# Attention output projection started before the sub-norm finishes, and mid-layer modulation tiles streamed through the first-stage buffer

A Trainium2 kernel in raw Bass, reviewed for correctness before it was run.

## The reference

~~~python
import math
import jax, jax.numpy as jnp
from jax import lax
import numpy as np
D_MODEL = 1024
BATCH = 1
SEQ = 512
DEPTH = 2
GRID_W = 64
CTX_LEN = 256
HEAD_DIM = 64
A_HEADS = D_MODEL // 128
A_KV_HEADS = A_HEADS // 4
A_GROUP = A_HEADS // A_KV_HEADS
B_HEADS = D_MODEL // 256
B_VDIM = 2 * HEAD_DIM
A_WIDTH = A_HEADS * HEAD_DIM
B_WIDTH = B_HEADS * B_VDIM
D_MIX = A_WIDTH + B_WIDTH
A_Q = A_HEADS * HEAD_DIM
A_KV = A_KV_HEADS * HEAD_DIM
B_QK = B_HEADS * 2 * HEAD_DIM
B_V = B_HEADS * B_VDIM
COL_SIZES = (A_Q, A_KV, A_KV, B_QK, B_QK, B_V)
D_IN = sum(COL_SIZES)
D_FF = ((8 * D_MODEL // 3 + 127) // 128) * 128
CONV_W = 3
Q_BLOCK = 128
ROPE_THETA = 10000.0
EPS = 1e-6
kernel_name = "hybrid_gqa_diffattn_convffn_dit"
def rmsnorm(x, g):
    xf = x.astype(jnp.float32)
    y = xf * lax.rsqrt(jnp.mean(xf * xf, axis=-1, keepdims=True) + EPS)
    return y.astype(x.dtype) * g
def modulate(h, shift, scale):
    return h * (1 + scale) + shift
def axial_rope_tables(rows, dtype):
    row = jnp.repeat(jnp.arange(rows, dtype=jnp.float32), GRID_W)
    col = jnp.tile(jnp.arange(GRID_W, dtype=jnp.float32), rows)
    quarter = HEAD_DIM // 4
    inv_freq = ROPE_THETA ** (-jnp.arange(quarter, dtype=jnp.float32) / quarter)
    ang_r = row[:, None] * inv_freq[None, :]
    ang_c = col[:, None] * inv_freq[None, :]
    cos = jnp.concatenate([jnp.cos(ang_r), jnp.cos(ang_r), jnp.cos(ang_c), jnp.cos(ang_c)], axis=-1)
    sin = jnp.concatenate([jnp.sin(ang_r), jnp.sin(ang_r), jnp.sin(ang_c), jnp.sin(ang_c)], axis=-1)
    return cos.astype(dtype), sin.astype(dtype)
def apply_rope(x, cos, sin):
    x1, x2, x3, x4 = jnp.split(x, 4, axis=-1)
    rot = jnp.concatenate([-x2, x1, -x4, x3], axis=-1)
    return x * cos + rot * sin
def split_cols(p):
    idx = np.cumsum(COL_SIZES)[:-1].tolist()
    return jnp.split(p, idx, axis=-1)
def gqa_heads(aq, ak, av, g_q, g_k):
    b, n, _ = aq.shape
    q = rmsnorm(aq.reshape(b, n, A_KV_HEADS, A_GROUP, HEAD_DIM), g_q).transpose(0, 2, 3, 1, 4)
    k = rmsnorm(ak.reshape(b, n, A_KV_HEADS, HEAD_DIM), g_k).transpose(0, 2, 1, 3)
    v = av.reshape(b, n, A_KV_HEADS, HEAD_DIM).transpose(0, 2, 1, 3)
    return q, k, v
def diff_heads(bq, bk, bv):
    b, n, _ = bq.shape
    q = bq.reshape(b, n, B_HEADS, 2, HEAD_DIM).transpose(0, 2, 3, 1, 4)
    k = bk.reshape(b, n, B_HEADS, 2, HEAD_DIM).transpose(0, 2, 3, 1, 4)
    v = bv.reshape(b, n, B_HEADS, B_VDIM).transpose(0, 2, 1, 3)
    return q, k, v
def gqa_attend(q, k, v):
    s = jnp.einsum('bkgqd,bknd->bkgqn', q, k) * (HEAD_DIM ** -0.5)
    p = jax.nn.softmax(s.astype(jnp.float32), axis=-1).astype(v.dtype)
    return jnp.einsum('bkgqn,bknd->bkgqd', p, v)
def diff_attend(q, k, v, lam):
    s = jnp.einsum('bhjqd,bhjnd->bhjqn', q, k) * (HEAD_DIM ** -0.5)
    p = jax.nn.softmax(s.astype(jnp.float32), axis=-1)
    a = (p[:, :, 0] - lam * p[:, :, 1]).astype(v.dtype)
    return jnp.einsum('bhqn,bhnv->bhqv', a, v)
def over_query_blocks(fn, q, q_axis, out_axis):
    n = q.shape[q_axis]
    nb = n // Q_BLOCK
    qb = q.reshape(q.shape[:q_axis] + (nb, Q_BLOCK) + q.shape[q_axis + 1:])
    qb = jnp.moveaxis(qb, q_axis, 0)
    ob = lax.map(fn, qb)
    ob = jnp.moveaxis(ob, 0, out_axis)
    return ob.reshape(ob.shape[:out_axis] + (n,) + ob.shape[out_axis + 2:])
def merge_heads(a_out, b_out, g_sub, lam_init):
    b, _, _, n, _ = a_out.shape
    a = a_out.transpose(0, 3, 1, 2, 4).reshape(b, n, A_WIDTH)
    bo = rmsnorm(b_out, g_sub) * (1.0 - lam_init)
    bo = bo.transpose(0, 2, 1, 3).reshape(b, n, B_WIDTH)
    return jnp.concatenate([a, bo], axis=-1)
def conv_ffn(h, w_up, conv_w, conv_b, w_down):
    u = h @ w_up
    u = lax.conv_general_dilated(u, conv_w[:, None, :], window_strides=(1,),
                                 padding=((CONV_W // 2, CONV_W // 2),),
                                 dimension_numbers=('NWC', 'WIO', 'NWC'),
                                 feature_group_count=u.shape[-1]) + conv_b
    g, v = jnp.split(u, 2, axis=-1)
    return (jax.nn.silu(g) * v) @ w_down
def setup_inputs(seed: int = 0) -> dict:
    key = jax.random.key(seed)
    ks = jax.random.split(key, 24)
    f32 = jnp.float32
    nrm = lambda k, shape, s: jax.random.normal(k, shape, f32) * s
    return {
        "x": nrm(ks[0], (BATCH, SEQ, D_MODEL), 1.0),
        "c": nrm(ks[1], (BATCH, D_MODEL), 1.0),
        "ctx": nrm(ks[2], (BATCH, CTX_LEN, D_MODEL), 1.0),
        "c_ctx": nrm(ks[3], (D_MODEL,), 1.0),
        "w_ada": nrm(ks[4], (DEPTH, D_MODEL, 6 * D_MODEL), 0.3 * D_MODEL ** -0.5),
        "b_ada": nrm(ks[5], (DEPTH, 6 * D_MODEL), 0.02),
        "g_attn": 1.0 + nrm(ks[6], (DEPTH, D_MODEL), 0.02),
        "w_in": nrm(ks[7], (DEPTH, D_MODEL, D_IN), D_MODEL ** -0.5),
        "g_qa": 1.0 + nrm(ks[8], (DEPTH, HEAD_DIM), 0.02),
        "g_ka": 1.0 + nrm(ks[9], (DEPTH, HEAD_DIM), 0.02),
        "lam_q1": nrm(ks[10], (DEPTH, HEAD_DIM), 0.1),
        "lam_k1": nrm(ks[11], (DEPTH, HEAD_DIM), 0.1),
        "lam_q2": nrm(ks[12], (DEPTH, HEAD_DIM), 0.1),
        "lam_k2": nrm(ks[13], (DEPTH, HEAD_DIM), 0.1),
        "g_sub": 1.0 + nrm(ks[14], (DEPTH, B_VDIM), 0.02),
        "w_o": nrm(ks[15], (DEPTH, D_MIX, D_MODEL), D_MIX ** -0.5),
        "g_ffn": 1.0 + nrm(ks[16], (DEPTH, D_MODEL), 0.02),
        "w_up": nrm(ks[17], (DEPTH, D_MODEL, 2 * D_FF), D_MODEL ** -0.5),
        "conv_w": nrm(ks[18], (DEPTH, CONV_W, 2 * D_FF), CONV_W ** -0.5),
        "conv_b": nrm(ks[19], (DEPTH, 2 * D_FF), 0.02),
        "w_down": nrm(ks[20], (DEPTH, D_FF, D_MODEL), D_FF ** -0.5),
        "g_final": 1.0 + nrm(ks[21], (D_MODEL,), 0.02),
    }
def reference(x, c, ctx, c_ctx, w_ada, b_ada, g_attn, w_in, g_qa, g_ka,
              lam_q1, lam_k1, lam_q2, lam_k2, g_sub, w_o, g_ffn,
              w_up, conv_w, conv_b, w_down, g_final):
    n = x.shape[1]
    rows = n // GRID_W
    cos, sin = axial_rope_tables(rows, x.dtype)
    f32 = jnp.float32
    x_lat, x_ctx = x, ctx
    for l in range(DEPTH):
        last = l == DEPTH - 1
        lam_init = 0.8 - 0.6 * math.exp(-0.3 * l)
        mod_x = (jax.nn.silu(c) @ w_ada[l] + b_ada[l])[:, None, :]
        mod_c = (jax.nn.silu(c_ctx) @ w_ada[l] + b_ada[l])[None, None, :]
        sh1x, sc1x, g1x, sh2x, sc2x, g2x = jnp.split(mod_x, 6, axis=-1)
        sh1c, sc1c, g1c, sh2c, sc2c, g2c = jnp.split(mod_c, 6, axis=-1)
        hx = modulate(rmsnorm(x_lat, g_attn[l]), sh1x, sc1x)
        hc = modulate(rmsnorm(x_ctx, g_attn[l]), sh1c, sc1c)
        aqx, akx, avx, bqx, bkx, bvx = split_cols(hx @ w_in[l])
        aqc, akc, avc, bqc, bkc, bvc = split_cols(hc @ w_in[l])
        qx, kx, vx = gqa_heads(aqx, akx, avx, g_qa[l], g_ka[l])
        qx, kx = apply_rope(qx, cos, sin), apply_rope(kx, cos, sin)
        qc, kc, vc = gqa_heads(aqc, akc, avc, g_qa[l], g_ka[l])
        k_all = jnp.concatenate([kc, kx], axis=2)
        v_all = jnp.concatenate([vc, vx], axis=2)
        a_out_x = over_query_blocks(lambda qb: gqa_attend(qb, k_all, v_all), qx, 3, 3)
        lam = (jnp.exp(jnp.sum(lam_q1[l].astype(f32) * lam_k1[l].astype(f32)))
               - jnp.exp(jnp.sum(lam_q2[l].astype(f32) * lam_k2[l].astype(f32))) + lam_init)
        dqx, dkx, dvx = diff_heads(bqx, bkx, bvx)
        dqx, dkx = apply_rope(dqx, cos, sin), apply_rope(dkx, cos, sin)
        dqc, dkc, dvc = diff_heads(bqc, bkc, bvc)
        dk_all = jnp.concatenate([dkc, dkx], axis=3)
        dv_all = jnp.concatenate([dvc, dvx], axis=2)
        b_out_x = over_query_blocks(lambda qb: diff_attend(qb, dk_all, dv_all, lam), dqx, 3, 2)
        x_lat = x_lat + g1x * (merge_heads(a_out_x, b_out_x, g_sub[l], lam_init) @ w_o[l])
        if not last:
            a_out_c = gqa_attend(qc, kc, vc)
            b_out_c = diff_attend(dqc, dkc, dvc, lam)
            x_ctx = x_ctx + g1c * (merge_heads(a_out_c, b_out_c, g_sub[l], lam_init) @ w_o[l])
        hx = modulate(rmsnorm(x_lat, g_ffn[l]), sh2x, sc2x)
        x_lat = x_lat + g2x * conv_ffn(hx, w_up[l], conv_w[l], conv_b[l], w_down[l])
        if not last:
            hc = modulate(rmsnorm(x_ctx, g_ffn[l]), sh2c, sc2c)
            x_ctx = x_ctx + g2c * conv_ffn(hc, w_up[l], conv_w[l], conv_b[l], w_down[l])
    return rmsnorm(x_lat, g_final)
_drawn_inputs = setup_inputs
def setup_inputs(seed=0):
    import zlib
    import numpy as np
    out = dict(_drawn_inputs(seed))
    spreads = {}
    factors = {'g_attn': 8.0,
     'g_qa': 8.0,
     'g_ka': 8.0,
     'lam_q1': 8.0,
     'lam_k1': 8.0,
     'lam_q2': 4.483,
     'lam_k2': 3.747,
     'g_sub': 8.0,
     'g_ffn': 8.0,
     'conv_b': 8.0,
     'g_final': 2.742}
    for name, (base, spread) in spreads.items():
        noise = np.random.default_rng([zlib.crc32(name.encode()), seed]).standard_normal(out[name].shape)
        drawn = base * np.exp(spread * noise) if base else spread * noise
        out[name] = __import__('jax').numpy.asarray(drawn.astype(out[name].dtype))
    for name, factor in factors.items():
        out[name] = (out[name] * factor).astype(out[name].dtype)
    return out
~~~

## The kernel before

This version passed the check below.

Parts that the change does not touch are left out, as marked.

~~~python
import math
from contextlib import ExitStack
import concourse.bass as bass
from concourse import mybir
D = 1024
DEPTH = 2
SEQ, CTX = 512, 256
TOK = SEQ + CTX
GRID_W = 64
P = 128
HD = 64
KT = D // P
A_HEADS, A_KV, B_HEADS = D // 128, D // 512, D // 256
FF_TILES = ((8 * D // 3 + 127) // 128)
EPS = 1e-6
SCALE = HD ** -0.5
N_ADA = 6 * KT
CHUNK = 384
UNIT = 1024
UNIT_K = 2
IN_UNITS = KT // UNIT_K
PARTS = [8, 8, FF_TILES - 16]
LAYER_UNITS = 6 * IN_UNITS + KT + 2 * FF_TILES + len(PARTS) * KT
N_UNITS = DEPTH * LAYER_UNITS
RAW, RING = 2, 4
PROBS = 8
TURNS = 3
FIRST_ADA = 2 * KT
ADA_GROUP = 2
LAYER_STEPS = [("project", 0, 0), ("project", 0, 1), ("project", 1, 0), ("attend", 0),
               ("project", 1, 1), ("project", 2, 0), ("attend", 1), ("project", 2, 1), ("attend", 2)]
LEADS = 4
LAM_INIT = [0.8 - 0.6 * math.exp(-0.3 * l) for l in range(DEPTH)]
S_IDENT, S_ONES = 0, 128
S_COS, S_SIN = 256, 512
S_BADA = 768
S_GATTN = S_BADA + DEPTH * N_ADA
S_GFFN = S_GATTN + DEPTH * KT
S_GFIN = S_GFFN + DEPTH * KT
S_CONV = S_GFIN + KT
S_GSUB = S_CONV + DEPTH * 2 * FF_TILES * 4
S_GQ = S_GSUB + DEPTH
S_GK = S_GQ + DEPTH * HD
S_END = S_GK + DEPTH * HD
LAM_COLS = DEPTH * 4 * HD
def token_groups(l):
    return [(0, SEQ), (SEQ, TOK)] if l < DEPTH - 1 else [(0, SEQ)]
def unit0(l):
    return l * LAYER_UNITS
def in_unit(l, p, c):
    return unit0(l) + (2 * p + c) * IN_UNITS
def wo_unit(l):
    return unit0(l) + 6 * IN_UNITS
def up_unit(l, part):
    return wo_unit(l) + KT + sum(2 * n + KT for n in PARTS[:part])
def down_unit(l, part):
    return up_unit(l, part) + 2 * PARTS[part]
def unit_width(n):
    return UNIT_K * CHUNK if n % LAYER_UNITS < 6 * IN_UNITS else UNIT
def unit_runs(a, b):
    cuts = [a] + [c for l in range(DEPTH) for c in (unit0(l), wo_unit(l)) if a < c < b] + [b]
    return [(c, d) for c, d in zip(cuts, cuts[1:]) if d > c]
def evac_index(n):
# ... lines 64 to 116 left out
def attention_plan():
# ... lines 118 to 120 left out
    for l in range(DEPTH):
        for p in range(3):
# ... lines 123 to 153 left out
            for i, it in enumerate(items):
                T = it["T"]
# ... lines 156 to 175 left out
def backbone(nc, x_in, cc_in, small_in, lam_in, ada_in, w_in, out, x_spill):
    f32, f32r, bf16 = mybir.dt.float32, mybir.dt.float32r, mybir.dt.bfloat16
    ALU = mybir.AluOpType
    ACT = mybir.ActivationFunctionType
    AX = mybir.AxisListType
# ... lines 181 to 187 left out
    KB = 1024
    R_X = base
    R_H = R_X + 35 * KB
    R_QKV = R_H + 48 * KB
    R_O = R_QKV + 48 * KB
    R_W = R_O + 24 * KB
    R_TAB = R_W + 40 * KB
    R_SMALL = R_TAB + 4 * KB
# ... lines 196 to 278 left out
    with ctx:
        ps = ctx.enter_context(nc.psum_tensor("ps", [P, 8, 512], f32))
        def sem(name):
            return ctx.enter_context(nc.semaphore(name))
# ... lines 283 to 361 left out
        def wait_unit(e, c, i=0):
# ... lines 363 to 366 left out
            else:
                e.wait_ge(unit_done, 4 * i + (c + 1 - done_in))
        norms = []
        for l in range(DEPTH):
# ... lines 371 to 392 left out
        def _(sp):
            def load_unit(c, i=0, first=False):
                if not first:
                    sp.wait_ge(w_lo_done, 4 * i + (c - RAW + 1))
                n = unit_width(c)
                sp.dma_start(w_raw[:, c % RAW, 0:n], w_in[4 * i + c, :, 0:n]).then_inc(w_loaded[c % RAW], 16)
            def load_ada(c, i=0, first=False):
                if not first:
                    sp.wait_ge(ada_used, 4 * i + (c - 1))
                sp.dma_start(ada_b[c % 2][:, :], ada_in[4 * i + c, :, :]).then_inc(ada_loaded[c % 2], 16)
            def load_c():
                sp.dma_start(c_bc[:, :, :].rearrange("p a k -> p (a k)"),
                             cc_in.partition_broadcast(P)).then_inc(c_loaded, 16)
            def units(a, b):
                for c, d in unit_runs(a, b):
                    with sp.Fori(0, (d - c) // RING) as i:
                        for j in range(RING):
                            load_unit(c + j, i)
            load_c()
            sp.dma_start(sm[:, :], small_in).then_inc(small_loaded, 16)
            sp.dma_start(lamv[:, :, :, :].rearrange("p l a k -> p (l a k)"), lam_in).then_inc(small_loaded, 16)
            for g in range(FIRST_ADA // ADA_GROUP):
                a = slice(g * ADA_GROUP, (g + 1) * ADA_GROUP)
                sp.dma_start(ada_first[:, a, :], ada_in[a, :, :].rearrange("a p k -> p a k")) \
                    .then_inc(first_ada_loaded[g], 16)
            sp.dma_start(x_sb[:, :, :], x_in).then_inc(x_loaded, 16)
            for n in range(RING):
                load_unit(n, first=n < RAW)
            a = FIRST_ADA
            for j in range(2):
                load_ada(a + j, first=True)
            for j in range(RING):
                load_unit(RING + j)
                if j:
                    load_ada(a + 2 * j)
                    load_ada(a + 2 * j + 1)
            units(2 * RING, wo_unit(0) + RING)
            sp.wait_ge(o_lo_done, sub_oh[1])
            load_c()
            a = 3 * KT
            for j in range(2):
                load_ada(a + j)
            for d in range(KT):
                load_unit(wo_unit(0) + RING + d)
                load_ada(a + 2 + 2 * d)
                load_ada(a + 3 + 2 * d)
            a = 5 * KT + 2
            for part, n in enumerate(PARTS):
                u = up_unit(0, part) + RING
                with sp.Fori(0, n // 2) as i:
                    for j in (0, 2):
                        for unit in (u + j, u + j + 1):
                            load_unit(unit, i)
                        for tile in (a + j, a + j + 1):
                            load_ada(tile, i)
                a += 2 * n
                u = down_unit(0, part) + RING
                if part == 1:
                    units(u, u + KT)
                else:
                    for j in range(KT):
                        load_unit(u + j)
                        if part == 0 or j in (1, 3):
                            load_ada(a)
                            a += 1
            assert a == DEPTH * N_ADA
            units(down_unit(0, len(PARTS) - 1) + KT + RING, N_UNITS)
        @block.gpsimd
        def _(pool):
            def split_unit(c, i=0):
                pool.wait_ge(w_hi_done, 4 * i + (c + 1))
                n = unit_width(c)
                nc.gpsimd.tensor_tensor(w_lo[:, c % RING, 0:n], w_raw[:, c % RAW, 0:n],
                                        w_hi[:, c % RING, 0:n].bitcast(f32), ALU.subtract).then_inc(w_lo_done, 1)
            def units(a, b):
                for c, d in unit_runs(a, b):
                    with pool.Fori(0, (d - c) // RING) as i:
                        for j in range(RING):
                            split_unit(c + j, i)
            for n in range(RING):
                split_unit(n)
            done = RING
            for l in range(DEPTH):
                for at_step, (what, p, *c) in enumerate(LAYER_STEPS):
                    if what == "project":
                        if LAYER_STEPS[at_step + 1][0] == "attend":
# ... lines 479 to 482 left out
                    for kind, s in phase_of(l, p)["order"]:
                        if kind != "S" or s["m"]:
                            continue
                        it, sid = s["item"], s["sid"]
# ... lines 487 to 512 left out
        def _(pe):
            def spread_stats(s, cols, pieces):
                for k, (bank, col) in enumerate(pieces):
                    g = stat_base(s) + cols + k
                    dg = dgo if s[0] == "sub" else dgn
                    pe.wait_ge(diag_done, g + 1)
                    nc.tensor.matmul(ps[:, bank, col:col + P], ones, dg[:, (cols + k) % 4, :],
                                     start=True, stop=True).then_inc(spread_done, 1)
            def norm_stats(j):
                groups = norms[j]
                pe.wait_ge(sqsum_done, KT * (j + 1))
                for t in range(n_tiles(groups)):
                    mm = nc.tensor.matmul(ps[:, 5, t:t + 1], sqsum[:, t * P:(t + 1) * P], ones[:, 0:1],
                                          start=True, stop=True)
                mm.then_inc(ss_done, 1)
                spread_stats(("norm", j), 0, [(6 + t // 4, (t % 4) * P) for t in range(n_tiles(groups))])
            def three(out, lhs, rhs, first, last):
                (lh, ll), (rh, rl_) = lhs, rhs
                nc.tensor.matmul(out, lh, rh, start=first, stop=False)
                nc.tensor.matmul(out, lh, rl_, start=False, stop=False)
                return nc.tensor.matmul(out, ll, rh, start=False, stop=last)
            def turn_tile(x, last_item=None):
                if "tile" not in x:
                    return
                pe.wait_ge(split_lo_done, x["his"])
                for g, b, m, store in x["groups"]:
                    if g >= 2:
                        pe.wait_ge(qk_stored, g - 1)
                    if last_item is not None:
                        pe.wait_ge(pt_lo_done, last_item["T"][-1]["tid"] + 1)
                        pe.wait_ge(o_done, last_item["id"] + 1)
                        last_item = None
                    for k in range(m):
                        mm = nc.tensor.transpose(ps[:, 6 + g % 2, k * P:(k + 1) * P],
                                                 split[:, x["tile"] % 2, b + k, :, :].rearrange("p a d -> p (a d)"),
                                                 ident)
                    mm.then_inc(qk_turned, 1)
            def project(l, p, c):
                ch = chunk_of(l, p, c)
                prev = ch["prev"]
                last_item = None if ch["after"] is None else phase_of(l, ch["after"])["items"][-1]
                for u in range(IN_UNITS):
                    n = ch["unit"] + u
                    pe.wait_ge(w_lo_done, n + 1)
                    if p == 0 and c == 0:
                        _, hs = norm_counts(2 * l)
                        pe.wait_ge(h_lo_done, hs + 2 * (UNIT_K * u + UNIT_K))
                    for x in ch["tiles"]:
                        t = x["t"]
                        if u == 0:
                            if last_item is not None:
                                if t == 0:
                                    pe.wait_ge(exp_done, last_item["S"][-1]["sid"] + 1)
                                elif t == 4:
                                    pe.wait_ge(pt_lo_done, last_item["T"][-1]["tid"] + 1)
                            elif prev:
                                pe.wait_ge(acc_copied, [y["acc"] for y in prev["tiles"] if y["t"] <= t][-1] + 1)
                        c0, c1 = x["cols"]
                        for kk in range(UNIT_K):
# ... lines 572 to 576 left out
                        if u == IN_UNITS - 1:
                            mm.then_inc(acc_done, 1)
                    if u < IN_UNITS - 1:
                        mm.then_inc(unit_done, 1)
                    if prev and u > 0:
                        for x in prev["tiles"][2 * u - 2:2 * u]:
# ... lines 583 to 586 left out
            def attend(l, p):
# ... lines 588 to 590 left out
                v_all = [x["vn"] + 1 for ch in (a, b) for x in ch["tiles"] if x["v"]][-1]
                pe.wait_ge(qk_stored, stored_all)
                pe.wait_ge(v_lo_done, v_all)
                left = b if p == 2 else chunk_of(l, p + 1, 0)
                pe.wait_ge(acc_copied, left["tiles"][-1]["acc"] + 1)
                for kind, s in ph["order"]:
                    it = s["item"]
                    if kind == "S":
# ... lines 599 to 603 left out
                        if sid >= 2:
                            pe.wait_ge(exp_done, sid - 1)
                        lhs = qk[:, qs, s["q"] * P:(s["q"] + 1) * P]
                        k0 = it["k0"]
                        while k0 < it["k1"]:
# ... lines 609 to 611 left out
                            nc.tensor.matmul(dst, lhs, qk[:, ks, k0:k1], start=True, stop=False)
                            mm = nc.tensor.matmul(dst, lhs, qk[:, ks + 1, k0:k1], start=False, stop=True)
                            k0 = k1
                        mm.then_inc(scores_done, 1)
                    elif kind == "T":
                        tid, j = s["tid"], s["j"]
                        if j == 0:
                            wait_probs(pe, it)
                        if tid >= TURNS:
                            pe.wait_ge(pt_lo_done, tid - TURNS + 1)
                        for qi in range(len(it["qt"])):
                            mm = nc.tensor.transpose(ps[:, 4 + tid % TURNS, qi * P:(qi + 1) * P],
                                                     p_sb[:, it["slots"][qi], j * P:(j + 1) * P], ident)
                        mm.then_inc(turned, 1)
                    else:
                        tid, j = s["tid"], s["j"]
                        nq = it["t1"] - it["t0"]
                        if j == 0 and it["id"] >= 1:
                            pe.wait_ge(o_done, it["id"])
                        pe.wait_ge(pt_lo_done, tid + 1)
                        vc = slice(P * (it["h"] // (A_HEADS // A_KV)), P * (it["h"] // (A_HEADS // A_KV)) + P) \
                            if p == 0 else slice(P * it["h"], P * it["h"] + P)
                        mm = three(ps[:, 7, 0:nq], (v_hi[:, s["kt"], vc], v_lo[:, s["kt"], vc]),
                                   (pt_hi[s["buf"]][:, 0:nq], pt_lo[s["buf"]][:, 0:nq]), j == 0, j == len(it["T"]) - 1)
                        mm.then_inc(pv_done, 1)
            def sub_stats(l):
                nt = n_tiles(token_groups(l))
                for b in range(B_HEADS):
                    pe.wait_ge(osq_done, sub_sq[l] + b + 1)
                    for t in range(nt):
                        mm = nc.tensor.matmul(ps[:, 5, b * nt + t:b * nt + t + 1], osq[:, b % 2, t * P:(t + 1) * P],
                                              ones[:, 0:1], start=True, stop=True)
                    mm.then_inc(ss_done, 1)
                for b in range(B_HEADS):
                    if b >= 1:
                        pe.wait_ge(o_normed, sub_sq[l] + b)
                    spread_stats(("sub", l), b * nt, [(6 + t // 4, (t % 4) * P) for t in range(nt)])
            def feature_unit(c, i, groups, kn, moving, wait_bank):
                pe.wait_ge(w_lo_done, 4 * i + (c + 1))
                if wait_bank:
                    pe.wait_ge(bank_read, 4 * i + (evac_index(c) - 3))
                mh, ml = moving
                for g, (t0, t1) in enumerate(groups):
                    for k in range(kn):
                        col = slice(k * P, (k + 1) * P)
                        mm = three(ps[:, 2 * (c % 4) + g, 0:t1 - t0], (w_hi[:, c % RING, col], w_lo[:, c % RING, col]),
                                   (mh[:, k, t0:t1], ml[:, k, t0:t1]), k == 0, k == kn - 1)
                mm.then_inc(unit_done, 1)
            pe.wait_ge(small_loaded, 32)
            for l in range(DEPTH):
                groups = token_groups(l)
                if l == 0:
                    norm_stats(0)
                for what, *args in LAYER_STEPS:
                    (project if what == "project" else attend)(l, *args)
                sub_stats(l)
                pe.wait_ge(o_lo_done, sub_oh[l] + KT * len(groups))
                first = wo_unit(l)
                for j in range(RING):
                    feature_unit(first + j, 0, groups, KT, (oh, ol), False)
                for j in range(RING):
                    feature_unit(first + RING + j, 0, groups, KT, (oh, ol), True)
                norm_stats(2 * l + 1)
                _, hs = norm_counts(2 * l + 1)
                for part, n in enumerate(PARTS):
                    if part == 0:
                        pe.wait_ge(h_lo_done, hs + KT * len(groups))
                    with pe.Fori(0, n // 2) as i:
                        for j in range(RING):
                            feature_unit(up_unit(l, part) + j, i, groups, KT, (h_hi, h_lo), True)
                    pe.wait_ge(a_lo_done, 1 + l * FF_TILES + sum(PARTS[:part + 1]))
                    with pe.Fori(0, KT // RING) as i:
                        for j in range(RING):
                            feature_unit(down_unit(l, part) + j, i, groups, n, (a_hi, a_lo), True)
                norm_stats(2 * l + 2)
        @block.scalar
        def _(act):
            A = nc.scalar.activation
            step = Steps(act, act_step)
            def unit_hi(c, i=0):
# ... lines 692 to 695 left out
                n = unit_width(c)
                A(w_hi[:, c % RING, 0:n], w_raw[:, c % RAW, 0:n], ACT.Copy).then_inc(w_hi_done, 1)
            def stats_sd(s, cols, width, n):
                ss_no = {("norm", 0): 1}
                k = 1
                for r in stat_order[1:]:
                    k += B_HEADS if r[0] == "sub" else 1
                    ss_no[r] = k
                act.wait_ge(ss_done, ss_no[s])
                A(n_sd[:, 0:cols], ps[:, 5, 0:cols], ACT.Sqrt, bias=eps[:, :], scale=1.0 / width).then_inc(sd_done, 1)
            def norm_hi(j):
                groups = norms[j]
# ... lines 708 to 719 left out
            def square_x(d, j, groups, i=0):
                T = groups[-1][1]
# ... lines 722 to 725 left out
            def tile_hi(ch, x):
                if x["v"]:
# ... lines 728 to 733 left out
                    else:
                        src = raw_of(ch, x["t"])[:, s0 * HD:(s0 + n) * HD]
                        dst = v_hi[:, x["t"], :]
                    A(dst, src, ACT.Copy).then_inc(v_hi_done, 1)
                if "tile" not in x:
                    return
# ... lines 740 to 754 left out
            def tile_store(x):
                for g, b, m, store in x.get("groups", []):
                    act.wait_ge(qk_turned, g + 1)
                    A(qk[:, store:store + m, x["t"] * P:(x["t"] + 1) * P],
                      ps[:, 6 + g % 2, 0:m * P].rearrange("p (m t) -> p m t", m=m), ACT.Copy).then_inc(qk_stored, 1)
            tiles = [x for ch in chunks for x in ch["tiles"] if "tile" in x]
            for n, x in enumerate(tiles):
                if n >= 2:
                    x["prev2"] = tiles[n - 2]["groups"][-1][0] + 1
            def chunk_copies(ch):
                q, l, p, c = ch["q"], ch["l"], ch["p"], ch["c"]
                for x in ch["tiles"]:
# ... lines 767 to 773 left out
                    c0, c1 = x["cols"]
                    A(raw_of(ch, x["t"])[:, c0:c1], ps[:, x["t"], c0:c1], ACT.Copy).then_inc(acc_copied, 1)
                if p == 0:
                    full = [x for x in ch["tiles"] if x["cols"][1] == CHUNK]
# ... lines 778 to 814 left out
            def attend(l, p):
# ... lines 816 to 832 left out
                for kind, s in phase_of(l, p)["order"]:
# ... lines 834 to 838 left out
                    elif kind == "T":
                        if s["j"] == 0:
                            while waiting and waiting[0]["item"] is it:
                                exponentials(waiting.pop(0))
                        tid = s["tid"]
                        nq = it["t1"] - it["t0"]
                        act.wait_ge(turned, tid + 1)
                        if s["buf_before"] is not None:
                            act.wait_ge(pv_done, s["buf_before"] + 1)
                        A(pt_hi[s["buf"]][:, 0:nq], ps[:, 4 + tid % TURNS, 0:nq], ACT.Copy).then_inc(pt_hi_done, 1)
                        while waiting:
                            exponentials(waiting.pop(0))
                    elif s["j"] == len(it["T"]) - 1:
# ... lines 852 to 855 left out
                        if p == 0:
                            r = slice(HD * (it["h"] % 2), HD * (it["h"] % 2) + HD)
                            A(o_sb[r, it["h"] // 2, it["t0"]:it["t1"]], ps[r, 7, 0:nq], ACT.Copy).then_inc(o_done, 1)
                        else:
                            A(o_sb[:, 4 + 2 * (p - 1) + it["h"], it["t0"]:it["t1"]], ps[:, 7, 0:nq], ACT.Copy) \
                                .then_inc(o_done, 1)
            act.wait_ge(c_loaded, 16)
# ... lines 863 to 865 left out
            act.wait_ge(lam_sum, 1)
            A(lamw[:, :], lamw[:, :], ACT.Exp).then_inc(lam_exp, 1)
            act.wait_ge(x_loaded, 16)
            for d in range(KT):
                square_x(d, 0, norms[0])
            norm_hi(0)
            for l in range(DEPTH):
                groups = token_groups(l)
                T = groups[-1][1]
                for what, *args in LAYER_STEPS:
                    (project if what == "project" else attend)(l, *args)
                last_item = phase_of(l, 2)["items"][-1]
                act.wait_ge(pv_done, last_item["T"][-1]["tid"] + 1)
                if l == 0:
                    act.dma_start(x_sb[:, :, :], x_in).then_inc(x_loaded, 16)
                else:
                    act.wait_ge(x_spilled, 16)
                    act.dma_start(x_sb[:, :, 0:SEQ], x_spill).then_inc(x_loaded, 16)
                act.wait_ge(o_done, last_item["id"] + 1)
                for b in range(B_HEADS):
                    if b >= 2:
                        act.wait_ge(ss_done, 1 + (B_HEADS + 2) * l + b - 1)
                    A(osq[:, b % 2, 0:T], o_sb[:, 4 + b, 0:T], ACT.Square).then_inc(osq_done, 1)
                stats_sd(("sub", l), B_HEADS * n_tiles(groups), B_HEADS * 32, l)
                for k in range(KT):
                    if k >= 4:
                        act.wait_ge(o_normed, sub_sq[l] + k - 3)
                    for g, (t0, t1) in enumerate(groups):
                        A(oh[:, k, t0:t1], o_sb[:, k, t0:t1], ACT.Copy).then_inc(o_hi_done, 1)
                if l == 0:
                    act.wait_ge(c_loaded, 32)
                    A(c_bc[:, :, :], c_bc[:, :, :], ACT.Silu).then_inc(c_ready, 1)
                for d in range(KT):
                    act.wait_ge(bank_read, evac_index(wo_unit(l) + d) + 1)
                    unit_hi(wo_unit(l) + d + RING)
                    square_x(d, 2 * l + 1, groups)
                norm_hi(2 * l + 1)
                for part, n in enumerate(PARTS):
                    pair0 = l * FF_TILES + sum(PARTS[:part])
                    A(act_scrap[:, :], sm[:, 0:1], ACT.Silu)
                    def pairs(i, part=part, pair0=pair0, groups=groups, T=T, l=l):
                        for half in range(2):
                            for gv, buf in enumerate((conv_g, conv_v)):
                                c = up_unit(l, part) + 2 * half + gv
                                wcol = S_CONV + (l * 2 * FF_TILES + gv * FF_TILES + sum(PARTS[:part]) + half) * 4
                                wait_unit(act, c, i)
                                act.wait_ge(a_lo_done, 2 * i + (pair0 + half + 1))
                                for g, (t0, t1) in enumerate(groups):
                                    ins = A(buf[:, t0:t1], ps[:, 2 * (c % 4) + g, 0:t1 - t0], ACT.Identity,
                                            bias=sm[:, bass.ds(8 * i + (wcol + 3), 1)],
                                            scale=sm[:, bass.ds(8 * i + (wcol + 1), 1)])
# ... lines 917 to 920 left out
                            act.wait_ge(prod_done, 2 * i + (pair0 + half + 1))
                            A(a_hi[:, 2 * i + half, 0:T], conv_g[:, 0:T], ACT.Copy).then_inc(a_hi_done, 1)
                    step.loop(n // 2, 0, pairs)
                    last_part = part == len(PARTS) - 1
# ... lines 925 to 931 left out
                if l == 0:
                    act.wait_ge(bank_read, evac_index(down_unit(0, len(PARTS) - 1) + KT - 1) + 1)
                    act.dma_start(x_spill, x_sb[:, :, 0:SEQ]).then_inc(x_spilled, 16)
                norm_hi(2 * l + 2)
                if l == 0:
                    act.wait_ge(x_spilled, 16)
            for k in range(KT):
                act.wait_ge(y_done, k + 1)
                act.dma_start(out[:, k, :], y_sb[:, k, :]).then_inc(stored, 16)
            act.wait_ge(stored, 16 * KT)
        @block.vector
        def _(dve):
            V = nc.vector
            step = Steps(dve, dve_step)
            def ada_tile(c, streams, i, dst):
                if isinstance(i, int) and c < FIRST_ADA:
                    dve.wait_ge(first_ada_loaded[c // ADA_GROUP], 16)
                    w = ada_first[:, c, :]
                else:
                    dve.wait_ge(ada_loaded[c % 2], 32 * i + 16 * ((c - FIRST_ADA) // 2 + 1))
                    w = ada_b[c % 2][:, :]
                if not isinstance(i, int) or c > 0:
                    dve.wait_ge(ada_used, 4 * i + c)
                for s in range(streams):
                    ins = V.tensor_tensor_reduce(ada_junk[:, :], w, c_bc[:, s, :], 1.0, 0.0, ALU.mult, ALU.add,
                                                 dst(s))
                    if s == streams - 1:
                        ins.then_inc(ada_used, 1)
                    else:
                        step(ins)
            def ada_straight(a, b, streams=2):
                for c in range(a, b):
                    ada_tile(c, streams, 0, lambda s: mod[:, s, c:c + 1])
            def add_bias(a, b, streams=2):
                dve.wait_ge(ada_used, b)
                for s in range(streams):
                    step(V.tensor_tensor(mod[:, s, a:b], mod[:, s, a:b], sm[:, S_BADA + a:S_BADA + b], ALU.add))
            def norm_gains(gs, scale_at, gain, streams=2):
# ... lines 970 to 974 left out
            def rope_tables(l):
                for n, col in enumerate((S_GQ, S_GK)):
                    g = sm[:, col + l * HD:col + (l + 1) * HD]
                    step(V.tensor_tensor(tabs[:, 2 * n, :, :], cos, g.unsqueeze(1).broadcast_to([P, 4, HD]), ALU.mult))
                    gv = g.rearrange("p (a b d) -> p a b d", a=2, b=2)
                    for t in range(4):
                        sv = sm[:, S_SIN + t * HD:S_SIN + (t + 1) * HD].rearrange("p (a b d) -> p a b d", a=2, b=2)
                        ov = tabs[:, 2 * n + 1, t, :].rearrange("p (a b d) -> p a b d", a=2, b=2)
                        for b in range(2):
                            step(V.tensor_tensor(ov[:, :, b, :], sv[:, :, b, :], gv[:, :, 1 - b, :], ALU.mult))
            def stats_scales(s, cols, banks_of):
                no = stat_index(s) + 1
                dve.wait_ge(sd_done, no)
                step(V.reciprocal(n_r[:, 0:cols], n_sd[:, 0:cols]))
            def diag(s, k):
                g = stat_base(s) + k
                dg = dgo if s[0] == "sub" else dgn
                if k >= 4:
                    dve.wait_ge(spread_done, g - 3)
                V.tensor_scalar(dg[:, k % 4, :], ident, n_r[:, k:k + 1], None, ALU.mult).then_inc(diag_done, 1)
            def add_squares(d, j, groups, i=0):
                T = groups[-1][1]
# ... lines 997 to 1002 left out
            def norm(j):
# ... lines 1004 to 1014 left out
                def lo(k, g):
                    t0, t1 = groups[g]
                    dve.wait_ge(h_hi_done, hs + k * len(groups) + g + 1)
                    V.scalar_tensor_tensor(h_lo[:, k, t0:t1], ht[:, k % 2, t0:t1], mod[:, g, l * N_ADA + sh + k:l * N_ADA + sh + k + 1],
                                           h_hi[:, k, t0:t1].bitcast(f32), ALU.add, ALU.subtract).then_inc(h_lo_done, 1)
                dve.wait_ge(spread_done, stat_base(s) + nt)
                for k in range(KT):
                    for g, (t0, t1) in enumerate(groups):
# ... lines 1023 to 1207 left out
            for l in range(DEPTH):
                for n in range(2):
                    step(V.tensor_tensor_reduce(ht[:, 0, 0:HD],
                                                lamv[:, l, 2 * n, :], lamv[:, l, 2 * n + 1, :], 1.0, 0.0,
                                                ALU.mult, ALU.add, lamw[:, 2 * l + n:2 * l + n + 1]))
            V.tensor_scalar(gsub[:, 0:1], sm[:, S_GSUB:S_GSUB + 1], 1.0 - LAM_INIT[0], None, ALU.mult) \
                .then_inc(lam_sum, 1)
            step(V.tensor_scalar(gsub[:, 1:2], sm[:, S_GSUB + 1:S_GSUB + 2], 1.0 - LAM_INIT[1], None, ALU.mult))
            dve.wait_ge(c_ready, 1)
            ada_straight(0, FIRST_ADA)
            add_bias(0, FIRST_ADA)
            norm_gains(gs1, KT, S_GATTN)
            rope_tables(0)
            dve.wait_ge(lam_exp, 1)
            for l in range(DEPTH):
                step(V.tensor_tensor(nlam[:, l:l + 1], lamw[:, 2 * l + 1:2 * l + 2], lamw[:, 2 * l:2 * l + 1],
                                     ALU.subtract))
                step(V.tensor_scalar(nlam[:, l:l + 1], nlam[:, l:l + 1], -LAM_INIT[l], None, ALU.add))
            for d in range(KT):
                add_squares(d, 0, norms[0])
            norm(0)
            for l in range(DEPTH):
                groups = token_groups(l)
                T = groups[-1][1]
                nt = n_tiles(groups)
                for what, *args in LAYER_STEPS:
                    (project if what == "project" else attend)(l, *args)
                s = ("sub", l)
                stats_scales(s, B_HEADS * nt, None)
                def o_lo(k):
                    for g, (t0, t1) in enumerate(groups):
                        dve.wait_ge(o_hi_done, sub_oh[l] + k * len(groups) + g + 1)
                        V.tensor_tensor(ol[:, k, t0:t1], o_sb[:, k, t0:t1], oh[:, k, t0:t1].bitcast(f32),
                                        ALU.subtract).then_inc(o_lo_done, 1)
                for b in range(B_HEADS):
                    for t in range(nt):
                        diag(s, b * nt + t)
                    dve.wait_ge(spread_done, stat_base(s) + (b + 1) * nt)
                    for g, (t0, t1) in enumerate(groups):
                        ins = V.scalar_tensor_tensor(o_sb[:, 4 + b, t0:t1], o_sb[:, 4 + b, t0:t1], gsub[:, l:l + 1],
                                                     ps[:, 6 + g, 0:t1 - t0], ALU.mult, ALU.mult)
                    ins.then_inc(o_normed, 1)
                for k in range(KT):
                    o_lo(k)
                def update(c, gate, x_col):
                    wait_unit(dve, c)
                    for g, (t0, t1) in enumerate(groups):
                        xs = x_sb[:, x_col, t0:t1]
                        ins = V.scalar_tensor_tensor(xs, ps[:, 2 * (c % 4) + g, 0:t1 - t0],
                                                     mod[:, g, l * N_ADA + gate + x_col:l * N_ADA + gate + x_col + 1],
                                                     xs, ALU.mult, ALU.add)
                    ins.then_inc(bank_read, 1)
                dve.wait_ge(x_loaded, 16 * (l + 2))
                for d in range(KT):
                    update(wo_unit(l) + d, 2 * KT, d)
                    add_squares(d, 2 * l + 1, groups)
                    if l == 0:
                        if d == 0:
                            dve.wait_ge(c_ready, 2)
                        ada_straight(3 * KT + 2 * d, 3 * KT + 2 * d + 2)
                if l == 0:
                    add_bias(3 * KT, 5 * KT)
                    norm_gains(gs2, 4 * KT, S_GFFN)
                norm(2 * l + 1)
                for part, n in enumerate(PARTS):
                    pair0 = l * FF_TILES + sum(PARTS[:part])
                    ada0 = 5 * KT + 2 * sum(PARTS[:part]) + (KT if part else 0)
                    def pairs(i, part=part, pair0=pair0, l=l, groups=groups, T=T, ada0=ada0):
                        for half in range(2):
                            for gv, buf in enumerate((conv_g, conv_v)):
                                c = up_unit(l, part) + 2 * half + gv
                                wcol = S_CONV + (l * 2 * FF_TILES + gv * FF_TILES + sum(PARTS[:part]) + half) * 4
# ... lines 1280 to 1332 left out
_OUT_SHAPE = (P, KT, SEQ)
def kernel(x, c, ctx, c_ctx, w_ada, b_ada, g_attn, w_in, g_qa, g_ka, lam_q1, lam_k1, lam_q2, lam_k2,
# ... lines 1335 to 1399 left out
    aps = [nc.dram_tensor(n, a.shape, mb.dt.from_np(a.dtype), kind="ExternalInput").ap() for n, a in arrays.items()]
    out = nc.dram_tensor("out_d", _OUT_SHAPE, mb.dt.float32, kind="ExternalOutput").ap()
    spill = nc.dram_tensor("x_spill_d", _OUT_SHAPE, mb.dt.float32, kind="Internal").ap()
# ... lines 1403 to 1407 left out
~~~

## The change

The change overlaps the start of the attention output projection with the differential-head normalisation. The high and low parts of output tiles 0 to 3 are made early, the first two projection units accumulate over those four tiles while the sub-norm statistics are still in progress, and they finish over tiles 4 to 7 afterwards. Twelve modulation tiles (24 to 35) now arrive in pairs through the wide `ada_first` buffer, which is idle at that point, instead of through the two-slot `ada_b`. Later modulation loads are renumbered so that all 96 tiles are still fetched.

~~~diff
--- before.py
+++ after.py
@@ -26,8 +26,9 @@
 PROBS = 8
 TURNS = 3
 FIRST_ADA = 2 * KT
 ADA_GROUP = 2
+MID_ADA, MID_END = 3 * KT, 3 * KT + 12
 LAYER_STEPS = [("project", 0, 0), ("project", 0, 1), ("project", 1, 0), ("attend", 0),
                ("project", 1, 1), ("project", 2, 0), ("attend", 1), ("project", 2, 1), ("attend", 2)]
 LEADS = 4
 LAM_INIT = [0.8 - 0.6 * math.exp(-0.3 * l) for l in range(DEPTH)]
@@ -428,16 +429,26 @@
                     load_ada(a + 2 * j + 1)
             units(2 * RING, wo_unit(0) + RING)
             sp.wait_ge(o_lo_done, sub_oh[1])
             load_c()
-            a = 3 * KT
-            for j in range(2):
-                load_ada(a + j)
+            def load_mid(g):
+                b = slice(g * ADA_GROUP, (g + 1) * ADA_GROUP)
+                a = slice(MID_ADA + g * ADA_GROUP, MID_ADA + (g + 1) * ADA_GROUP)
+                sp.dma_start(ada_first[:, b, :], ada_in[a, :, :].rearrange("a p k -> p a k")) \
+                    .then_inc(first_ada_loaded[g], 16)
+            groups = (MID_END - MID_ADA) // ADA_GROUP
+            load_mid(0)
+            load_mid(1)
             for d in range(KT):
                 load_unit(wo_unit(0) + RING + d)
-                load_ada(a + 2 + 2 * d)
-                load_ada(a + 3 + 2 * d)
-            a = 5 * KT + 2
+                if d + 2 < groups:
+                    load_mid(d + 2)
+                elif d == groups - 2:
+                    load_ada(MID_END)
+                    load_ada(MID_END + 1)
+            for a in range(MID_END + 2, 5 * KT):
+                load_ada(a)
+            a = 5 * KT
             for part, n in enumerate(PARTS):
                 u = up_unit(0, part) + RING
                 with sp.Fori(0, n // 2) as i:
                     for j in (0, 2):
@@ -451,9 +462,9 @@
                     units(u, u + KT)
                 else:
                     for j in range(KT):
                         load_unit(u + j)
-                        if part == 0 or j in (1, 3):
+                        if part == 0 or j % 2 == 0:
                             load_ada(a)
                             a += 1
             assert a == DEPTH * N_ADA
             units(down_unit(0, len(PARTS) - 1) + KT + RING, N_UNITS)
@@ -641,12 +652,24 @@
                     for t in range(nt):
                         mm = nc.tensor.matmul(ps[:, 5, b * nt + t:b * nt + t + 1], osq[:, b % 2, t * P:(t + 1) * P],
                                               ones[:, 0:1], start=True, stop=True)
                     mm.then_inc(ss_done, 1)
+                for j in range(2):
+                    output_part(wo_unit(l) + j, token_groups(l), range(4), sub_oh[l])
                 for b in range(B_HEADS):
                     if b >= 1:
                         pe.wait_ge(o_normed, sub_sq[l] + b)
                     spread_stats(("sub", l), b * nt, [(6 + t // 4, (t % 4) * P) for t in range(nt)])
+            def output_part(c, groups, ks, base):
+                pe.wait_ge(w_lo_done, c + 1)
+                for k in ks:
+                    pe.wait_ge(o_lo_done, base + (k + 1) * len(groups))
+                    for g, (t0, t1) in enumerate(groups):
+                        col = slice(k * P, (k + 1) * P)
+                        mm = three(ps[:, 2 * (c % 4) + g, 0:t1 - t0], (w_hi[:, c % RING, col], w_lo[:, c % RING, col]),
+                                   (oh[:, k, t0:t1], ol[:, k, t0:t1]), k == 0, k == KT - 1)
+                if ks[-1] == KT - 1:
+                    mm.then_inc(unit_done, 1)
             def feature_unit(c, i, groups, kn, moving, wait_bank):
                 pe.wait_ge(w_lo_done, 4 * i + (c + 1))
                 if wait_bank:
                     pe.wait_ge(bank_read, 4 * i + (evac_index(c) - 3))
@@ -664,11 +687,12 @@
                     norm_stats(0)
                 for what, *args in LAYER_STEPS:
                     (project if what == "project" else attend)(l, *args)
                 sub_stats(l)
-                pe.wait_ge(o_lo_done, sub_oh[l] + KT * len(groups))
                 first = wo_unit(l)
-                for j in range(RING):
+                for j in range(2):
+                    output_part(first + j, groups, range(4, KT), sub_oh[l])
+                for j in range(2, RING):
                     feature_unit(first + j, 0, groups, KT, (oh, ol), False)
                 for j in range(RING):
                     feature_unit(first + RING + j, 0, groups, KT, (oh, ol), True)
                 norm_stats(2 * l + 1)
@@ -880,19 +904,23 @@
                     act.dma_start(x_sb[:, :, :], x_in).then_inc(x_loaded, 16)
                 else:
                     act.wait_ge(x_spilled, 16)
                     act.dma_start(x_sb[:, :, 0:SEQ], x_spill).then_inc(x_loaded, 16)
+                def output_hi(k):
+                    for g, (t0, t1) in enumerate(groups):
+                        A(oh[:, k, t0:t1], o_sb[:, k, t0:t1], ACT.Copy).then_inc(o_hi_done, 1)
                 act.wait_ge(o_done, last_item["id"] + 1)
                 for b in range(B_HEADS):
                     if b >= 2:
                         act.wait_ge(ss_done, 1 + (B_HEADS + 2) * l + b - 1)
                     A(osq[:, b % 2, 0:T], o_sb[:, 4 + b, 0:T], ACT.Square).then_inc(osq_done, 1)
+                    if b >= 1:
+                        output_hi(b - 1)
+                output_hi(B_HEADS - 1)
                 stats_sd(("sub", l), B_HEADS * n_tiles(groups), B_HEADS * 32, l)
-                for k in range(KT):
-                    if k >= 4:
-                        act.wait_ge(o_normed, sub_sq[l] + k - 3)
-                    for g, (t0, t1) in enumerate(groups):
-                        A(oh[:, k, t0:t1], o_sb[:, k, t0:t1], ACT.Copy).then_inc(o_hi_done, 1)
+                for k in range(4, KT):
+                    act.wait_ge(o_normed, sub_sq[l] + k - 3)
+                    output_hi(k)
                 if l == 0:
                     act.wait_ge(c_loaded, 32)
                     A(c_bc[:, :, :], c_bc[:, :, :], ACT.Silu).then_inc(c_ready, 1)
                 for d in range(KT):
@@ -946,10 +974,14 @@
             def ada_tile(c, streams, i, dst):
                 if isinstance(i, int) and c < FIRST_ADA:
                     dve.wait_ge(first_ada_loaded[c // ADA_GROUP], 16)
                     w = ada_first[:, c, :]
+                elif isinstance(i, int) and MID_ADA <= c < MID_END:
+                    dve.wait_ge(first_ada_loaded[(c - MID_ADA) // ADA_GROUP], 32)
+                    w = ada_first[:, c - MID_ADA, :]
                 else:
-                    dve.wait_ge(ada_loaded[c % 2], 32 * i + 16 * ((c - FIRST_ADA) // 2 + 1))
+                    loads = c - FIRST_ADA if c < MID_ADA else c - FIRST_ADA - (MID_END - MID_ADA)
+                    dve.wait_ge(ada_loaded[c % 2], 32 * i + 16 * (loads // 2 + 1))
                     w = ada_b[c % 2][:, :]
                 if not isinstance(i, int) or c > 0:
                     dve.wait_ge(ada_used, 4 * i + c)
                 for s in range(streams):
@@ -1232,24 +1264,27 @@
                 nt = n_tiles(groups)
                 for what, *args in LAYER_STEPS:
                     (project if what == "project" else attend)(l, *args)
                 s = ("sub", l)
-                stats_scales(s, B_HEADS * nt, None)
                 def o_lo(k):
                     for g, (t0, t1) in enumerate(groups):
                         dve.wait_ge(o_hi_done, sub_oh[l] + k * len(groups) + g + 1)
                         V.tensor_tensor(ol[:, k, t0:t1], o_sb[:, k, t0:t1], oh[:, k, t0:t1].bitcast(f32),
                                         ALU.subtract).then_inc(o_lo_done, 1)
+                for k in range(4):
+                    o_lo(k)
+                stats_scales(s, B_HEADS * nt, None)
                 for b in range(B_HEADS):
                     for t in range(nt):
                         diag(s, b * nt + t)
                     dve.wait_ge(spread_done, stat_base(s) + (b + 1) * nt)
                     for g, (t0, t1) in enumerate(groups):
                         ins = V.scalar_tensor_tensor(o_sb[:, 4 + b, t0:t1], o_sb[:, 4 + b, t0:t1], gsub[:, l:l + 1],
                                                      ps[:, 6 + g, 0:t1 - t0], ALU.mult, ALU.mult)
                     ins.then_inc(o_normed, 1)
-                for k in range(KT):
-                    o_lo(k)
+                    if b >= 1:
+                        o_lo(4 + b - 1)
+                o_lo(KT - 1)
                 def update(c, gate, x_col):
                     wait_unit(dve, c)
                     for g, (t0, t1) in enumerate(groups):
                         xs = x_sb[:, x_col, t0:t1]
~~~

## The check

The check is the build for the chip, then a run in the instruction-level simulator with its race detector on. The run must end, and the outputs must be finite and agree with the reference within bounds. The ways it can end:

A. it passes
B. a data race: two accesses to the same memory (SBUF, PSUM or DRAM) that nothing orders, a PSUM bank conflict among them
C. a semaphore race: a wait that different increments can meet, or an increment or clear that is not ordered with a wait and can change what the wait sees
D. deadlock or hang: instructions wait on each other for ever, whether the build finds the cycle, the simulator stops, or the run times out
E. NaN or inf turns up in an output or on the way
F. wrong values: finite, but they differ from the reference by more than the check allows
G. a read of memory that was never written or still holds another tile's data, or an access out of bounds
H. the build refuses the kernel: no space, an operand or instruction that the hardware rules do not allow, or a check of the builder such as low-precision accumulation
I. the chip stops the program with an error

## The review, before the run

**PSUM.** `wo_unit(0)` is 24 and `wo_unit(1)` is 124, both 0 mod 4. The two early units therefore use banks 0–3. `sub_stats` writes bank 5 before them, and in between `spread_stats` writes banks 6 and 7. The Trainium skill's "PSUM — Partial Sum Buffer" says a starting matmul clears bits only in its own bank, so the open sums survive. `start` is set only at `k == 0`. `unit_done` is raised once per unit, under `if ks[-1] == KT - 1`.

**oh/ol handshake.** PE waits `o_lo_done, base + (k + 1) * len(groups)`. DVE emits `o_lo` in k order, and each one waits for the matching `o_hi_done`. For k = 4..7, ACT waits `o_normed, sub_sq[l] + k - 3`. DVE asks for `o_lo(4 + b - 1)` only after norm b, so tile 4+b-1 was normalised one step earlier. PE reaches `spread_stats` once `o_lo` 0–3 are done, and DVE does those before `stats_scales`. There is no cycle here.

**Modulation counts.** Tile 36 is the fifth load of slot 0: (36-16-12)//2+1 = 5, which is right. Mid tiles wait for 32 on `first_ada_loaded[g]`, the second load of that semaphore, which is right. Load numbering runs 40–55, 56–63, 64–79, 80–91, then 92–95 for even j, and satisfies `assert a == DEPTH * N_ADA`.

**Memory overlays.** Twelve tiles of 4 KB make 48 KB, the size of one large region. SP issues them after `o_lo_done >= sub_oh[1]`. The addresses of `ada_first`, `oh`, `ol` and `osq` are in omitted lines. An overlap with `oh`/`ol`, or of `osq` with the earlier `oh` writes, would be a race, and the visible code does not exclude it. The choice of exactly 12 tiles suggests a deliberate fit.

**SP order in the output projection, layer 0 (least trusted).** `load_ada` still waits `ada_used, 4 * i + (c - 1)`. That is a global tile count, not a count of uses of `ada_b`. SP now issues:

- d=0..3: units wo+4..wo+7 and mid groups 2..5.
- d=4: unit wo+8. Then `elif d == groups - 2` (6-2 = 4) fires, giving `load_ada(36)` and `load_ada(37)`.
- d=5: unit wo+9.

`load_ada(36)` needs `ada_used >= 35`, so tile 34 must be consumed; `load_ada(37)` needs tile 35. DVE consumes tiles 34 and 35 at its d=5, through `ada_straight(3 * KT + 2 * d, ...)`. That call comes after `update(wo+5)` and `add_squares(5)`.

`add_squares(5)` needs ACT's `square_x(5)`. In ACT's loop, `unit_hi(wo_unit(l) + d + RING)` precedes `square_x(d)`. At d=5 that is `unit_hi(wo+9)`, which reads `w_raw` for unit wo+9. SP has not issued that load, because it is stopped at `load_ada(36)`.

The resulting cycle is:

- SP waits for DVE's tile 34, with `ada_used` stuck at 34.
- DVE waits for `square_x(5)`.
- ACT waits for the load of unit wo+9.
- SP would issue that load only after tiles 36 and 37.

PE can still finish wo+6 and wo+7, then waits in `norm_stats` for `sqsum_done`. Pool waits for `w_hi_done`. Nobody else raises `ada_used`.

The old order avoided this. At SP's d it loaded unit wo+4+d and then waited only for the tiles DVE consumes at the same d. At d=4 that was tile 34, needing `ada_used >= 33`, which DVE's d=4 supplies. The new order asks one DVE iteration too far ahead. The slots of `ada_b` are actually free, since they last held tiles 22 and 23, so the wait is stricter than the data needs.

The bodies of `square_x`, `add_squares` and `unit_hi` are partly omitted. Their roles leave little room: `norm_stats` expects `KT` increments of `sqsum_done` per norm, and `unit_hi` cannot read `w_raw` before its load.

**Numerics.** The accumulation order per output is unchanged, so no drift is expected.

Chances: A 6%, B 6%, C 1%, D 83%, E 0.5%, F 2%, G 1%, H 0.5%, I 0%.

Forecast: D

## The result

The version deadlocked.

~~~text
DeadlockException: Deadlock detected!
simulate(): machine quiescent with 43 timeline(s) still parked — deadlock:
  core 0 I-13562: parked on SemWait { wait: SyncWait { sync_type: semaphore, id: 147, ant_name: Some("sq_done"), wait_mode: sem_ge_imm, wait_value: Some(14), wait_reg: None }, receive_overhead_ns: 11 }
  core 0 I-236: parked on SemWait { wait: SyncWait { sync_type: semaphore, id: 114, ant_name: Some("ada_used"), wait_mode: sem_ge_imm, wait_value: Some(35), wait_reg: None }, receive_overhead_ns: 0 }
  core 0 I-4193: parked on DeviceAcquire { device: Engine { engine: PE, component: WAIT_STAGE }, role: OTHER, parts: DeviceParts { mask: 65535, mode: 0 } }
  core 0 I-4193: parked on SemWait { wait: SyncWait { sync_type: semaphore, id: 148, ant_name: Some("sqsum_done"), wait_mode: sem_ge_imm, wait_value: Some(16), wait_reg: None }, receive_overhead_ns: 29 }
  core 0 I-4194: parked on DeviceAcquire { device: Engine { engine: PE, component: WAIT_STAGE }, role: OTHER, parts: DeviceParts { mask: 65535, mode: 0 } }
  core 0 I-4195: parked on DeviceAcquire { device: Engine { engine: PE, component: WAIT_STAGE }, role: OTHER, parts: DeviceParts { mask: 65535, mode: 0 } }
  core 0 I-4196: parked on DeviceAcquire { device: Engine { engine: PE, component: WAIT_STAGE }, role: OTHER, parts: DeviceParts { mask: 65535, mode: 0 } }
  core 0 I-4197: parked on DeviceAcquire { device: Engine { engine: PE, component: WAIT_STAGE }, role: OTHER, parts: DeviceParts { mask: 65535, mode: 0 } }
  core 0 I-4198: parked on DeviceAcquire { device: Engine { engine: PE, component: WAIT_STAGE }, role: OTHER, parts: DeviceParts { mask: 65535, mode: 0 } }
  core 0 I-4200: parked on DeviceAcquire { device: Engine { engine: PE, component: WAIT_STAGE }, role: OTHER, parts: DeviceParts { mask: 65535, mode: 0 } }
  core 0 I-4202: parked on DeviceAcquire { device: Engine { engine: PE, component: WAIT_STAGE }, role: OTHER, parts: DeviceParts { mask: 65535, mode: 0 } }
  core 0 I-4204: parked on DeviceAcquire { device: Engine { engine: PE, component: ISSUE_QUEUE }, role: OTHER, parts: DeviceParts { mask: 65535, mode: 0 } }
  core 0 I-892: parked on SemWait { wait: SyncWait { sync_type: semaphore, id: 117, ant_name: Some("w_hi_done"), wait_mode: sem_ge_reg, wait_value: None, wait_reg: Some("Pool_tmp_889") }, receive_overhead_ns: 35 }
  core 0 I-894: parked on DeviceAcquire { device: Engine { engine: Pool, component: WAIT_STAGE }, role: OTHER, parts: DeviceParts { mask: 65535, mode: 0 } }
[cut]
~~~

## The repair

A later version passed the same check. Against the failing version:

~~~diff
--- before.py
+++ after.py
@@ -437,20 +437,20 @@
                     .then_inc(first_ada_loaded[g], 16)
             groups = (MID_END - MID_ADA) // ADA_GROUP
             load_mid(0)
             load_mid(1)
             for d in range(KT):
                 load_unit(wo_unit(0) + RING + d)
                 if d + 2 < groups:
                     load_mid(d + 2)
                 elif d == groups - 2:
-                    load_ada(MID_END)
-                    load_ada(MID_END + 1)
+                    load_ada(MID_END, first=True)
+                    load_ada(MID_END + 1, first=True)
             for a in range(MID_END + 2, 5 * KT):
                 load_ada(a)
             a = 5 * KT
             for part, n in enumerate(PARTS):
                 u = up_unit(0, part) + RING
                 with sp.Fori(0, n // 2) as i:
                     for j in (0, 2):
                         for unit in (u + j, u + j + 1):
                             load_unit(unit, i)
~~~

## Why

**The fault.** In the SP queue of layer 0, the loop `for d in range(KT):` first issues `load_unit(wo_unit(0) + RING + d)` and then, on trips 0 to 4, modulation loads. `groups` is 12 / 2 = 6, so trips 0 to 3 load mid groups 2 to 5. On trip 4 `elif d == groups - 2:` holds, and SP runs `load_ada(MID_END)` and `load_ada(MID_END + 1)`, which are tiles 36 and 37. `load_ada` begins with `sp.wait_ge(ada_used, 4 * i + (c - 1))`. For tile 36 that is 35, the value in the message.

`ada_used` rises once per tile, in order, so 35 means that tile 34 has been consumed. On DVE, trip d runs `update`, then `add_squares`, then `ada_straight(3 * KT + 2 * d, 3 * KT + 2 * d + 2)`. Trip 4 consumes tiles 32 and 33 and leaves the count at 34. Tile 34 belongs to trip 5, behind `add_squares(5)`.

**The cycle, in code order.**
- SP stands at `load_ada(36)` on trip 4. The load of unit wo+9 belongs to trip 5 and comes later in its queue.
- ACT on trip 5 runs `unit_hi(wo_unit(l) + d + RING)`, unit wo+9, before `square_x(d, 2 * l + 1, groups)`. It cannot copy a unit that SP has not loaded.
- DVE on trip 5 stands in `add_squares(5)`, before tile 34. Eight squares for norm 0 plus six for norm 1 make 14, the `sq_done` value in the message.
- SP needs tile 34.

The other printed waits follow. PE has passed all eight output units and sits in `norm_stats(1)`, where `KT * (j + 1)` is 16, the `sqsum_done` value. Pool waits on `w_hi_done`, which ACT's unit copies raise.

Before the change, SP's trip d loaded tiles 26+2d and 27+2d. Their waits needed tiles 24+2d and 25+2d, which DVE consumes on the same trip d, and unit wo+4+d had already been issued. The new tiles ask for one DVE trip more.

The wait is also stricter than the buffer needs. `c - 1` means "tile c-2, the last holder of this slot, is used". After the change the last holders in `ada_b` are tiles 22 and 23, because 24 to 35 go through `ada_first`. The DVE side subtracted those twelve in `loads`; the SP side kept `c - 1` for tiles 36 and 37, whose slots were last held by tile c-14. From tile 38 on, tile c-2 is again the last holder and `c - 1` is right.

**The repair.** `first=True` on both calls skips the `ada_used` wait, so SP goes on to unit wo+9 and the cycle is gone. Both changed lines matter: without its own flag, tile 37 would wait for 36, which is tile 35, also DVE's trip 5 (that half alone was not run).

It is a cure, because other waits already order the reuse:
- DVE's tile 25, on trip 0, runs only after waiting for `ada_used >= 25`, so tiles 22 and 23 are consumed.
- `update(wo+2)` and its `bank_read` come later on DVE.
- ACT waits for that `bank_read` before `unit_hi(wo+6)`.
- Pool's split of wo+6 follows through `w_hi_done`.
- SP's `load_unit(wo+8)` waits for `w_lo_done` of wo+6, and tiles 36 and 37 come after it.

The later pass, with the race detector on, agrees. Tiles 38 and 39 keep their waits, but they come after the whole loop, when all units up to wo+11 have been issued.

The early output units, the reordered `o_lo` calls, the mid loads and the load renumbering are unchanged by the repair, and the repaired version passed, so they are not enough to cause the stop without the two waits. Taking the twelve bypassed tiles out of the wait value of tiles 36 and 37 alone (later tiles need the full count, since `ada_used` counts every tile), or issuing tiles 36 and 37 on trip 5 after wo+9, should also break the cycle (not run).

**Not settled.** The message is cut, and the printed part has no line for ACT's wait. The bodies of `unit_hi`, `square_x` and `add_squares` are partly left out. ACT's place follows from program order and the counts of 14 and 35.

## On a chip

It would hang on a chip too, since the cycle is made of semaphore waits in fixed program order and does not depend on timing. This rests on the code and on the Trainium skill's "Debugging Trainium Hangs", which lists unsatisfiable semaphore waits among the usual causes of a kernel hang and describes how such a run ends in an execution timeout.

## The review in hindsight

The review found the fault and chose the right letter. The deciding step was to read the `ada_used` wait as "a global tile count, not a count of uses of `ada_b`", and then to place tile 34 at DVE trip 5 and unit wo+9 behind SP's stop. "SP waits for DVE's tile 34, with `ada_used` stuck at 34" matches the printed wait for 35. The forecast that PE would finish wo+7 and stop in `norm_stats` for `sqsum_done` also matches.

Comparing the old order at d=4, where 33 and 34 sufficed, with the new one confirmed that the change made the cycle.

One small gap remains. "The slots of `ada_b` are actually free, since they last held tiles 22 and 23" names the last holders but does not show that they were consumed by then. The chain from DVE's `ada_used` wait through `bank_read`, `w_hi_done` and `w_lo_done` to `load_unit(wo+8)` shows it.

## What to carry to other kernels

When some items of a stream are moved out of a ring buffer, redo the index arithmetic on both sides: the consumer's load count and the producer's wait for a free slot. A slot wait written as "item c-2 is used" becomes too strict for the first items after the gap, whose slots were last held by items before it; later items still need it. When one in-order queue carries two streams, list for each blocking wait which consumer trip satisfies it, and check that this trip needs nothing issued later in the same queue.
